# A change to a kernel

A Trainium2 kernel in Tile. Each change is traced through the code before it is run; then its result is given, and at the end why.

## The inputs

From the reference program:

~~~python
D_MODEL = 1024
BATCH = 1
SEQ = 512
DEPTH = 2
N_MIXERS = 2
N_POOL_LAYERS = (DEPTH + 1) // 2
N_MLA_LAYERS = DEPTH // 2
POOL_WINDOWS = (2, 4, 8, 16)
N_POOL_GROUPS = len(POOL_WINDOWS)
POOL_GROUP = D_MODEL // N_POOL_GROUPS
N_HEADS = D_MODEL // 128
QK_NOPE_DIM = 128
QK_ROPE_DIM = 64
V_HEAD_DIM = 128
Q_LORA_RANK = 3 * D_MODEL // 8
KV_LORA_RANK = D_MODEL // 8
QK_HEAD_DIM = QK_NOPE_DIM + QK_ROPE_DIM
ROPE_THETA = 10000.0
Q_BLOCK = 128
D_FF = ((8 * D_MODEL // 3 + 255) // 256) * 256
RMS_EPS = 1e-6
DEPTH_2 = 1
PLE_DIM = 256
D_MIX = D_MODEL
HEAD_DIM = 64
CONV_W = D_MIX // 4
CONV_K = 3
NSA_HEADS = 6
NSA_KV_HEADS = 2
NSA_GROUP = NSA_HEADS // NSA_KV_HEADS
NSA_W = NSA_HEADS * HEAD_DIM
NSA_KV_W = NSA_KV_HEADS * HEAD_DIM
CMP_BLOCK = 32
CMP_STRIDE = 16
SLC_BLOCK = 64
SLC_TOPK = 16
WIN = 512
FORCE_SCORE = 1e4
DIL_PAIRS = ((128, 1), (512, 4), (2048, 16))
DIL_HEADS_PER_PAIR = 2
DIL_HEADS = DIL_HEADS_PER_PAIR * len(DIL_PAIRS)
DIL_BLOCK = 128
def setup_inputs(seed=0):
    out = dict(first_inputs(seed))
    for name, value in second_inputs(seed + 1).items():
        if name != "x":
            out[name + "_2"] = value
    return out
def setup_inputs(seed=0):
    import zlib
    import numpy as np
    out = dict(_drawn_inputs(seed))
    spreads = {}
    factors = {'norm_mix': 3.482,
     'norm_ffn': 3.234,
     'norm_final': 8.878,
     'pool_scale': 3.473,
     'mla_q_norm': 8.0,
     'mla_kv_norm': 8.0,
     'conv_b_2': 78.855,
     'norm_mix_2': 5.715,
     'cmp_pe_2': 25.025,
     'p_2': 8.0,
     'cmp_w1_2': 3.026,
     'w_ple_gate_2': 8.0,
     'w_ple_proj_2': 8.0}
    for name, (base, spread) in spreads.items():
        noise = np.random.default_rng([zlib.crc32(name.encode()), seed]).standard_normal(out[name].shape)
        drawn = base * np.exp(spread * noise) if base else spread * noise
        out[name] = __import__('jax').numpy.asarray(drawn.astype(out[name].dtype))
    for name, factor in factors.items():
        out[name] = (out[name] * factor).astype(out[name].dtype)
    return out
~~~

## The kernel

This version passes the check below. Parts that the changes do not touch are left out, as marked.

~~~python
import itertools
import math
from contextlib import ExitStack, contextmanager
import numpy as np
import concourse.bass as bass
import concourse.tile as tile
from concourse import mybir
F32 = mybir.dt.float32
F32R = mybir.dt.float32r
I32 = mybir.dt.int32
AF = mybir.ActivationFunctionType
OP = mybir.AluOpType
AX = mybir.AxisListType.X
PSUM = bass.MemoryType.PSUM
RAW = 4
TMP = 4
T = 512
D = 1024
KT = D // 128
DFF = 2816
EPS = 1e-6
BIG = 1.0e30
POOL_WINDOWS = (2, 4, 8, 16)
R_MIX0, R_FFN0, R_MIX1, R_FFN1 = 0, 8, 16, 24
R_FIN, R_PSC, R_MIX2, R_QN, R_KVN, R_CW, R_CB, R_PE, R_END = 32, 40, 48, 56, 59, 60, 66, 68, 100
C_AB, C_AC, C_AH, C_AZ = 0, 256, 512, 768
C_NQ, C_KC, C_VC, C_KS, C_VS, C_KW, C_VW = 1024, 1408, 1536, 1664, 1792, 1920, 2048
C_NG, C_NZ, C_DQ, C_DK, C_DV, C_DZ = 2176, 2194, 2578, 2962, 3346, 3730
PT_OFF = {0: 0, 1: 512, 3: 896, 2: 1024}
def shape_constants():
# ... lines 31 to 37 left out
    same = (p[None, :] // 32 == p[:, None] // 32) & (p[None, :] <= p[:, None])
# ... lines 39 to 45 left out
    for v in range(2):
        for g, win in enumerate(POOL_WINDOWS):
            cnt = np.minimum(o + 1 + 128 * v, win).astype(np.float32)
            pool[:, v, g] = np.where((d >= 0) & (d < win), 1.0 / cnt[None, :], 0.0)
# ... lines 50 to 53 left out
    inv = np.tile(inv.astype(np.float32), 4).reshape(128, 1)
    c["tab"] = np.concatenate([ident, cm, prev, tri, dm2, cmpm.reshape(128, 128), inv], axis=1)
    return c
def gain_table(i):
    rows = [i["norm_mix"][0], i["norm_ffn"][0], i["norm_mix"][1], i["norm_ffn"][1], i["norm_final"], i["pool_scale"][0],
            i["norm_mix_2"][0], i["mla_q_norm"][0], i["mla_kv_norm"][0], i["conv_w_2"][0], i["conv_b_2"][0], i["cmp_pe_2"][0]]
    return np.ascontiguousarray(np.concatenate([np.asarray(r).reshape(-1, 128) for r in rows]).T)
def laid_out(inputs):
    a = {n: np.asarray(inputs[n]) for n in _INS}
    a["gains"] = gain_table(a)
    a["xT"] = a["x"][0].T
    a["pT"] = a["p_2"][0, 0].T
    for n, c in shape_constants().items():
        a["c_" + n] = c
    return {n: np.ascontiguousarray(v) for n, v in a.items()}
class Build:
    def __init__(self, tc, I, out, stop=None):
        self.tc, self.nc, self.I, self.out, self.stop = tc, tc.nc, I, out, stop
    def run(self):
        with ExitStack() as ctx:
# ... lines 74 to 76 left out
            first = ctx.enter_context(ExitStack())
            first.enter_context(self.banks_of("first", mm=6, t=2))
            with self.phase("p0"):
                self.pool_layer()
            if self.stop == "pool":
                return self.dump()
            with self.phase("rope"):
                self.outer = self.sb
                with self.phase("f0"):
                    self.ffn(0, R_MIX1, self.rope_tables)
                if self.stop == "ffn0":
                    return self.dump()
                self.mla(first)
            if self.stop == "mla":
                return self.dump()
            with self.phase("f1", mm=6, t=2):
                self.ffn(1, R_END)
            with self.phase("b2"):
                self.block2()
            with self.phase("tail", mm=4, s=2, t=2):
                self.tail()
    def dump(self):
        for m in range(KT):
            self.nc.sync.dma_start(self.out[m * 128:(m + 1) * 128, :], self.x[m])
    def storage(self):
        e = lambda name: self.stack_.enter_context(self.tc.tile_pool(name=name, bufs=1))
        self.cp = e("cp")
        self.xp = e("xp")
        self.ap = e("ap")
        self.wp = e("wp")
        self.sp = e("sp")
    @contextmanager
    def phase(self, name, **banks):
        with ExitStack() as c:
            old = self.sb, self.banks, self.ps
            self.sb = c.enter_context(self.tc.tile_pool(name=name, bufs=1, reuse_waits="tile"))
            if banks:
                c.enter_context(self.banks_of(name, **banks))
            yield
            self.sb, self.banks, self.ps = old
    @contextmanager
    def banks_of(self, name, **banks):
        old = self.banks, self.ps
        with self.tc.tile_pool(name=name + "ps", bufs=1, space=PSUM, reuse_waits="tile") as ps:
            self.banks, self.ps = banks, ps
            yield
            self.banks, self.ps = old
    sb = ps = banks = None
    acc = {}
    def g(self, tag, bufs=1, dt=F32, shape=(128, 512), name=None, pool=None):
        return (pool or self.sb).tile(list(shape), dt, name=name or tag, tag=tag, bufs=bufs)
    def small(self, name, n=1, bufs=2):
        return self.sp.tile([128, n], F32, name=name, tag=f"{name}{n}", bufs=bufs)
    def bank(self, tag, name):
        return self.ps.tile([128, 512], F32, name=name, tag=tag, bufs=self.banks[tag])
    def weight(self, loads, name, n=1024, eng=None):
        nc = self.nc
        raw = self.wp.tile([128, n], F32, name=name + "_raw", tag="raw", bufs=RAW)
        for view, src in loads:
            nc.sync.dma_start(view(raw), src)
        hi = self.wp.tile([128, n], F32R, name=name + "_hi", tag="whi", bufs=4)
        lo = self.wp.tile([128, n], F32R, name=name + "_lo", tag="wlo", bufs=4)
        nc.scalar.copy(hi, raw)
        (eng or nc.vector).tensor_tensor(lo, raw, hi.bitcast(F32), op=OP.subtract)
        return hi, lo
    def wcols(self, w, r0, nk, c0, nc_, name, eng=None):
        src = w[r0:r0 + nk * 128, c0:c0 + nc_].rearrange("(k p) c -> p k c", p=128)
        v = lambda t: t.rearrange("p (k c) -> p k c", k=nk)
        hi, lo = self.weight([(v, src)], name, nk * nc_, eng)
        return v(hi), v(lo)
    def mm3(self, ps, w, x, start, stop):
        mm = self.nc.tensor.matmul
        mm(ps, w[0], x[0], start=start, stop=False)
        mm(ps, w[0], x[1], start=False, stop=False)
        mm(ps, w[1], x[0], start=False, stop=stop)
    def split(self, src, pair, gain=None):
        nc = self.nc
        hi, lo = pair
        if gain is None:
            nc.scalar.copy(hi, src)
            nc.vector.tensor_tensor(lo, src, hi.bitcast(F32), op=OP.subtract)
        else:
            nc.scalar.activation(hi, src, AF.Copy, scale=gain)
            nc.vector.scalar_tensor_tensor(lo, src, gain, hi.bitcast(F32), op0=OP.mult, op1=OP.subtract)
        return hi, lo
    def pair(self, tag, bufs=1):
        return self.g(tag + "h", bufs, F32R), self.g(tag + "l", bufs, F32R)
    def act_pair(self, m):
        hi = self.ap.tile([128, 512], F32R, name=f"ahi{m}", tag="ahi", bufs=8)
        lo = self.ap.tile([128, 512], F32R, name=f"alo{m}", tag="alo", bufs=8)
        return hi, lo
    def gain(self, row, m=0):
        return self.gt[:, row + m:row + m + 1]
    def constants(self):
        nc, I = self.nc, self.I
        c = lambda shape, name, dt=F32: self.cp.tile(list(shape), dt, name=name)
# ... lines 173 to 181 left out
        self.x = [self.xp.tile([128, 512], F32, name=f"x{m}") for m in range(KT)]
        self.rbc = c([128, 512], "rbc")
    def late_constants(self):
        nc, I = self.nc, self.I
        c = lambda shape, name, dt=F32: self.cp.tile(list(shape), dt, name=name)
        tab = c([128, 1153], "tab")
        nc.sync.dma_start(tab, I["c_tab"])
        self.ident = tab[:, 0:128]
        self.cm = tab[:, 128:640]
        self.dm0 = tab[:, 640:896]
        self.dm2 = tab[:, 896:1024]
        self.cmpm = tab[:, 1024:1152].rearrange("p (b n) -> p b n", b=4)
        self.inv = tab[:, 1152:1153]
    def column_sums(self, ssq, name, t=None, ones=None):
        nc = self.nc
        t = self.bank("t", name + "_ps") if t is None else t
        for c in range(4):
            nc.tensor.matmul(t[:, c:c + 1], ssq[:, c * 128:(c + 1) * 128], self.ones if ones is None else ones, start=True, stop=True)
        return t[:, :4]
    def rstd(self, sums, n, name):
        nc = self.nc
        v = self.small(f"{name}_v", sums.shape[-1])
        nc.vector.tensor_scalar(v, sums, 1.0 / n, EPS, op0=OP.mult, op1=OP.add)
        return self.rsqrt(v, name), v
    def rsqrt(self, v, name):
        nc = self.nc
        y, e = (self.small(f"{name}_{q}", v.shape[-1]) for q in "ye")
        nc.scalar.activation(y, v, AF.Sqrt)
        nc.vector.reciprocal(y, y)
        nc.vector.tensor_tensor(e, y, v, op=OP.mult)
        nc.vector.scalar_tensor_tensor(e, e, -0.5, y, op0=OP.mult, op1=OP.mult)
        nc.vector.scalar_tensor_tensor(y, e, 1.5, y, op0=OP.add, op1=OP.mult)
        return y
    def spread_bank(self, cols, t):
        for c in range(4):
            self.nc.tensor.transpose(t[:, c * 128:(c + 1) * 128], cols[:, c:c + 1].to_broadcast([128, 128]), self.ident)
    def spread(self, cols, out):
        t = self.bank("t", "spread_ps")
        self.spread_bank(cols, t)
        self.nc.vector.tensor_copy(out, t)
        return out
    def accumulate(self, acc, sq):
        if acc is None:
            return sq
        self.nc.vector.tensor_tensor(acc, acc, sq, op=OP.add)
        return acc
    def boundary(self, m, row):
        if m == 0:
            self.acts = []
        self.acts.append(self.split(self.x[m], self.act_pair(m), self.gain(row, m)))
    def squares(self, m, tmp, row=None, eng=None):
        if m == 0:
            self.acc[row] = tmp()
        sq = tmp() if m else self.acc[row]
        if row is None:
            self.nc.scalar.activation(sq, self.x[m], AF.Square)
        else:
            self.nc.scalar.activation(sq, self.x[m], AF.Square, scale=self.gain(row, m))
        if m:
            (eng or self.nc.vector).tensor_tensor(self.acc[row], self.acc[row], sq, op=OP.add)
    def boundary_end(self, t=None):
        rcol, self.vcol = self.rstd(self.column_sums(self.acc[None], "bsum", t), D, "brstd")
        self.spread(rcol, self.rbc)
    def pool_layer(self):
        nc, I = self.nc, self.I
# ... lines 247 to 256 left out
        zr = self.wp.tile([128, 640], F32R, name="zr", tag="whi", bufs=4)
# ... lines 258 to 263 left out
        for k in range(4):
            ss = self.small("ss0")
            junk = self.wp.tile([128, 1024], F32, name="junk", tag="wlo", bufs=4)
# ... lines 267 to 292 left out
    def ffn(self, i, row, mid=None):
        nc, I = self.nc, self.I
        wg, wu, wd = I["ffn_w_gate"][i], I["ffn_w_up"][i], I["ffn_w_down"][i]
        acts, rbc = self.acts, self.rbc
        tb = self.bank("t", "bsum")
        def gate_up(c):
            res = []
            for w, nm in ((wg, "g"), (wu, "u")):
                b = [self.bank("mm", f"{nm}{i}_{c}_{j}") for j in range(2)]
                for kh in range(2):
                    blk = self.wcols(w, kh * 512, 4, c * 256, 256, f"w{nm}{i}_{c}_{kh}")
                    for k in range(4):
                        kk = kh * 4 + k
                        for j in range(2):
                            self.mm3(b[j], [a[:, k, j * 128:(j + 1) * 128] for a in blk], acts[kk], kk == 0, kk == 7)
                res.append(b)
                if c == 0 and nm == "u":
                    for m in range(KT):
                        self.squares(m, lambda: self.g("tmp", TMP))
                    self.boundary_end(tb)
            mids = []
            for j in range(2):
                t = self.g("gr", 3)
                nc.vector.tensor_tensor(t, res[0][j], rbc, op=OP.mult)
                nc.scalar.activation(t, t, AF.Silu)
                u = self.g("ur", 3)
                nc.vector.tensor_tensor(u, res[1][j], rbc, op=OP.mult)
                nc.vector.tensor_tensor(u, u, t, op=OP.mult)
                mids.append(self.split(u, self.pair("mid", 8)))
            return mids
        def down(k0, mids, last):
            n = len(mids)
            wcol = 1024 // n
            for q in range(1024 // wcol):
                blk = self.wcols(wd, k0 * 128, n, q * wcol, wcol, f"wd{i}_{k0}_{q}")
                for j in range(wcol // 128):
                    m = q * (wcol // 128) + j
                    ps = self.bank("mm", f"d{i}_{k0}_{m}")
                    for k in range(n):
                        self.mm3(ps, [a[:, k, j * 128:(j + 1) * 128] for a in blk], mids[k], k == 0, k == n - 1)
                    nc.vector.tensor_tensor(self.x[m], ps, self.x[m], op=OP.add)
                    if last:
                        self.boundary(m, row)
                        tmp = lambda: self.g("ur", 3) if m else self.g("gr", 3)
                        if i == 1: self.squares(m, tmp, None, nc.vector)
                        if i == 1:
                            self.squares(m, tmp, R_FIN, nc.gpsimd)
        pend = []
        for group in ((0,), (1, 2), (3, 4), (5, 6), (7, 8), (9, 10)):
            mids = []
            if group[0] == 5 and mid is not None:
                mid()
            for c in group:
                mids += gate_up(c)
            if pend:
                down(*pend, False)
            pend = (2 * group[0], mids)
        down(*pend, True)
    def rope_tables(self):
        nc, I = self.nc, self.I
        pi = self.g("gr", 3, I32)
        src = I["positions"]
# ... lines 355 to 380 left out
    def rotate(self, ps, cos, sin):
# ... lines 382 to 384 left out
        nc.vector.tensor_tensor(a, ps, cos, op=OP.mult)
# ... lines 386 to 392 left out
        return a
    def stack(self, src, h, tag, bufs, eng=None):
        nc = self.nc
        s = self.g(tag, bufs, F32R)
        own, oth = slice(64 * h, 64 * h + 64), slice(64 - 64 * h, 128 - 64 * h)
        nc.scalar.copy(s[own], src[own])
        (eng or nc.vector).tensor_tensor(s[oth], src[own], s[own].bitcast(F32), op=OP.subtract)
        return s
    def causal_probs(self, scores, name, coef=None, scale=None):
        nc = self.nc
        P = self.g("p", 2, shape=(128, 1280))
# ... lines 404 to 431 left out
        hi = self.g("pth", 2, F32R, (128, w_all))
        lo = self.g("ptl", 2, F32R, (128, w_all))
# ... lines 434 to 443 left out
    def causal_values(self, ps, v, pt, start, stop):
        for j in range(4):
            n = 512 - 128 * j
            self.mm3(ps[:, 128 * j:], v(j), [a[:, PT_OFF[j]:PT_OFF[j] + n] for a in pt], start and j == 0, stop and j == 3)
    def mla(self, first):
        nc, I = self.nc, self.I
        wdn, wuq, wukv, wo = I["mla_w_down"][0], I["mla_w_uq"][0], I["mla_w_ukv"][0], I["mla_w_o"][0]
        out = self.outer
        opair = lambda tag: (self.g(tag + "h", 1, F32R, pool=out), self.g(tag + "l", 1, F32R, pool=out))
        with self.phase("mlah"):
# ... lines 454 to 457 left out
            def down(c0):
                b = [self.bank("mm", f"dn{c0}_{j}") for j in range(2)]
                for kh in range(2):
                    blk = self.wcols(wdn, kh * 512, 4, c0, 256, f"wdn{c0}_{kh}")
                    for k in range(4):
                        kk = kh * 4 + k
                        for j in range(2):
                            self.mm3(b[j], [a[:, k, j * 128:(j + 1) * 128] for a in blk], acts[kk], kk == 0, kk == 7)
                return b
            def factor(sq, n, name):
                v = self.small(name + "_v", 4)
                self.column_sums(sq, name, tf[:, n:n + 4], self.third if n == 0 else self.ones)
                nc.vector.scalar_tensor_tensor(v, self.vcol, 128.0 * EPS, tf[:, n:n + 4], op0=OP.mult, op1=OP.add)
                nc.vector.tensor_scalar(v, v, 1.0 / 128.0, None, op0=OP.mult)
                return self.rsqrt(v, name)
            def sum_squares(m, ps, acc):
                cq[m] = self.split(ps, opair(f"cq{m}"), self.gain(R_QN, m))
                sq = tmp()
                nc.scalar.activation(sq, ps, AF.Square)
                return self.accumulate(acc, sq)
# ... lines 478 to 481 left out
            raw = self.wp.tile([128, 512], F32, name="wkr_raw", tag="raw", bufs=RAW)
            rv = raw.rearrange("p (k c) -> p k c", k=8)
            nc.sync.dma_start(rv, wdn[:, 512:576].rearrange("(k p) c -> p k c", p=128))
            wkr = self.wp.tile([128, 8, 128], F32R, name="wkr", tag="whi", bufs=4)
# ... lines 486 to 518 left out
            fq = self.cp.tile([128, 2, 4], F32, name="fq")
# ... lines 520 to 525 left out
            with self.banks_of("mla1", mm=3, o=1, s=2, t=2):
                next(heads, None)
    def mla_heads(self, wuq, wukv, wo, cq, ckv, kr, fq):
        nc = self.nc
        cos, sin = self.cos, self.sin
        heads, vals, rope, wkv, wqn = {}, {}, {}, {}, {}
        wq4 = wuq.rearrange("(k p) (h c) -> p k h c", p=128, c=192)
        def rope_pair(hp):
            if hp % 2 == 0:
                v = lambda t: t.rearrange("p (k h c) -> p k h c", k=3, h=4)
                loads = [((lambda t, k=k: v(t)[:, k]), wq4[:, k, 2 * hp:2 * hp + 4, 128:192]) for k in range(3)]
                self.wqr = [a.rearrange("p (k c) -> p k c", k=3) for a in self.weight(loads, f"wqr{hp}", 768, nc.gpsimd)]
            ps = self.bank("mm", f"qr{hp}")
            for k in range(3):
                self.mm3(ps, [a[:, k, (hp % 2) * 128:(hp % 2 + 1) * 128] for a in self.wqr], cq[k], k == 0, k == 2)
            qr = self.rotate(ps, cos, sin)
            for h in range(2):
                rope[2 * hp + h] = self.stack(qr, h, "qst", 4, nc.gpsimd)
        def weights(hp):
            v2 = lambda t: t.rearrange("p (k h c) -> p k h c", k=3, h=2)
            loads = [((lambda t, k=k: v2(t)[:, k]), wq4[:, k, 2 * hp:2 * hp + 2, 0:128]) for k in range(3)]
            wqn[hp] = [v2(a) for a in self.weight(loads, f"wqn{hp}", 768, nc.gpsimd)]
            wkv[hp] = self.weight([(lambda t: t, wukv[:, hp * 512:(hp + 1) * 512])], f"wkv{hp}", 512, nc.gpsimd)
        def value_pair(hp):
            wv = [a.rearrange("p (h c) -> p h c", h=2)[:, :, 128:256] for a in wkv[hp]]
            for c2 in range(2):
                ps = self.bank("mm", f"v{hp}{c2}")
                for c in range(2):
                    s = slice((2 * c2 + c) * 128, (2 * c2 + c + 1) * 128)
                    self.mm3(ps[:, c * 256:(c + 1) * 256].rearrange("p (h e) -> p h e", h=2), [a[:, s] for a in ckv], wv, True, True)
                vals[hp, c2] = self.split(ps, self.act_pair(f"v{hp}{c2}"))
        def query_key(h):
            hp, h2 = h // 2, h % 2
            ps = self.bank("mm", f"qn{h}")
            for k in range(3):
                self.mm3(ps, [a[:, k, h2] for a in wqn[hp]], cq[k], k == 0, k == 2)
            q = self.split(ps, self.pair("qn", 3))
            ps = self.bank("mm", f"kn{h}")
            self.mm3(ps, [a[:, h2 * 256:h2 * 256 + 128] for a in wkv[hp]], ckv, True, True)
            heads[h] = (rope.pop(h), q, self.split(ps, self.pair("kn", 3)))
        def attend(h):
            st, q, k_ = heads.pop(h)
            half = slice(64 * (h % 2), 64 * (h % 2) + 64)
            def scores(s, i, n):
                b = slice(i * 128, (i + 1) * 128)
                mm = nc.tensor.matmul
                mm(s, q[0][:, b], k_[0][:, :n], start=True, stop=False)
                mm(s, q[0][:, b], k_[1][:, :n], start=False, stop=False)
                mm(s, q[1][:, b], k_[0][:, :n], start=False, stop=False)
                mm(s, st[:, b], kr[0][:, :n], start=False, stop=False)
                mm(s, st[half, b], kr[1][half, :n], start=False, stop=True)
# ... lines 577 to 579 left out
            return self.split(ps, self.act_pair(f"o{h}"))
        def out_proj(k0, o, last):
            for q in range(4):
                blk = self.wcols(wo, k0 * 128, 4, q * 256, 256, f"wo{k0}_{q}")
                for j in range(2):
                    m = 2 * q + j
                    ps = self.bank("mm", f"wo{k0}_{m}")
                    for k in range(4):
                        self.mm3(ps, [a[:, k, j * 128:(j + 1) * 128] for a in blk], o[k], k == 0, k == 3)
                    nc.vector.tensor_tensor(self.x[m], ps, self.x[m], op=OP.add)
                    if last:
                        self.boundary(m, R_FFN1)
# ... lines 592 to 610 left out
    def boundary2_end(self):
        nc = self.nc
        t = self.bank("t", "fsum")
        self.column_sums(self.acc[None], "fsum", t=t[:, 0:4])
        self.column_sums(self.acc[R_FIN], "fsum2", t=t[:, 4:8])
        v = self.small("vv", 8)
        nc.vector.tensor_scalar(v, t[:, :8], 1.0 / D, None, op0=OP.mult)
        nc.vector.tensor_scalar(v[:, :4], v[:, :4], EPS, None, op0=OP.add)
        nc.vector.scalar_tensor_tensor(v[:, 4:], v[:, :4], EPS, v[:, 4:], op0=OP.mult, op1=OP.add)
        y = self.rsqrt(v, "frstd")
        self.spread(y[:, 4:], self.rbc)
        self.r1, self.r2 = y[:, :4], y[:, 4:]
    def norm_x(self):
        r1b = self.spread(self.r1, self.g("tmp", TMP))
        for k in range(KT):
            self.nc.vector.scalar_tensor_tensor(self.x[k], self.x[k], self.gain(R_FIN, k), r1b, op0=OP.mult, op1=OP.mult)
    def proj(self, segs, name):
        w = self.I["w_in_2"][0]
        b, blks = [], []
        ncol = 128 * len(segs)
        for kh in range(2):
            loads = []
            nk = 4
            view = lambda t: t.rearrange("p (k c) -> p k c", k=nk)
            rows = w[kh * 512:(kh + 1) * 512]
            if len(segs) == 2 and not isinstance(segs[0], tuple) and segs[1] == segs[0] + 128:
                loads.append((view, rows[:, segs[0]:segs[0] + 256].rearrange("(k p) c -> p k c", p=128)))
            else:
                for j, s in enumerate(segs):
                    parts = s if isinstance(s, tuple) else (s,)
                    wd = 128 // len(parts)
                    for q, c0 in enumerate(parts):
                        o = j * 128 + q * wd
                        loads.append(((lambda t, o=o, wd=wd: view(t)[:, :, o:o + wd]), rows[:, c0:c0 + wd].rearrange("(k p) c -> p k c", p=128)))
            blks.append([view(a) for a in self.weight(loads, f"{name}w{kh}", nk * ncol)])
        for j in range(len(segs)):
            b.append(self.bank("mm", f"{name}_{j}"))
            for k in range(8):
                self.mm3(b[j], [a[:, k % 4, j * 128:(j + 1) * 128] for a in blks[k // 4]], self.acts[k], k == 0, k == 7)
        return b
    def scaled(self, ps, tag="tmp", bufs=TMP, by=None, pool=None):
        t = self.g(tag, bufs, pool=pool)
        self.nc.vector.tensor_tensor(t, ps, self.rbc if by is None else by, op=OP.mult)
        return t
    def silu2(self, ps, tag):
        t = self.scaled(ps, tag, 1, pool=self.outer)
        th = self.g("tmp", TMP)
        self.nc.scalar.activation(th, t, AF.Tanh, scale=0.5)
        self.nc.vector.scalar_tensor_tensor(t, th, 1.0, t, op0=OP.add, op1=OP.mult)
        return t
    def keys(self, kf, tag, bufs=1):
        nc = self.nc
        kd = []
        lo = self.g(tag + "l", bufs, F32R)
        for h in range(2):
            s = slice(64 * h, 64 * h + 64)
            o = slice(64 - 64 * h, 128 - 64 * h)
            t = self.g(f"{tag}{h}", bufs, F32R)
            nc.scalar.copy(t[s], kf[s])
            nc.scalar.copy(t[o], kf[s])
            nc.vector.tensor_tensor(lo[s], kf[s], t[s].bitcast(F32), op=OP.subtract)
            kd.append(t)
        return kd, lo
    def values(self, vf, tag, bufs=1):
        nc = self.nc
        t = self.bank("t", tag + "_t")
        for b in range(4):
            nc.tensor.transpose(t[:, b * 128:(b + 1) * 128], vf[:, b * 128:(b + 1) * 128], self.ident)
        tv = t.rearrange("p (b h e) -> p b h e", b=4, h=2)
        hi = self.g(tag + "h", bufs, F32R, (128, 4, 192))
        lo = self.g(tag + "l", bufs, F32R, (128, 4, 192))
        for a in (hi, lo):
            nc.vector.tensor_copy(a[:, :, 64:128], self.zeros[:, :].unsqueeze(1).to_broadcast([128, 4, 64]))
        for h in range(2):
            s = slice(128 * h, 128 * h + 64)
            nc.scalar.copy(hi[:, :, s], tv[:, :, h])
            nc.vector.tensor_tensor(lo[:, :, s], tv[:, :, h], hi[:, :, s].bitcast(F32), op=OP.subtract)
        return hi, lo
    def branch_gates(self):
# ... lines 690 to 692 left out
        raw = self.wp.tile([128, 144], F32, name="wng_raw", tag="raw", bufs=RAW)
        nc.sync.dma_start(v(raw), w[:, C_NG:C_NG + 18].rearrange("(k p) c -> p k c", p=128))
        wg = self.wp.tile([128, 8, 36], F32R, name="wng", tag="whi", bufs=4)
        nc.scalar.copy(wg[:, :, :18], v(raw))
        nc.vector.tensor_tensor(wg[:, :, 18:], v(raw), wg[:, :, :18].bitcast(F32), op=OP.subtract)
        ps = self.bank("mm", "ng")
# ... lines 699 to 711 left out
        gates = self.cp.tile([128, 4, 18], F32, name="gates")
        nc.vector.tensor_tensor(gates, tv[:, :, 0], self.r2.unsqueeze(2).to_broadcast([128, 4, 18]), op=OP.mult)
        g2 = self.cp.tile([128, 4, 18], F32, name="gates2")
# ... lines 715 to 719 left out
    def compressed(self, qfs):
        nc, I = self.nc, self.I
# ... lines 722 to 745 left out
        h1s = self.cp.tile([128, 62], F32, name="h1s")
        th = self.cp.tile([128, 62], F32, name="h1t")
# ... lines 748 to 752 left out
        w2 = self.cp.tile([128, 64], F32, name="w2")
        nc.sync.dma_start(w2, I["cmp_w2_2"][0].rearrange("v h e -> (v h) e"))
        kcf = self.cp.tile([128, 32], F32, name="kcf")
# ... lines 756 to 760 left out
        vcf = self.cp.tile([128, 128], F32, name="vcf")
# ... lines 762 to 792 left out
        nc.vector.reciprocal(den, den)
        dv = den.rearrange("p (b r g) -> p b r g", b=4, r=3)
        for r in range(3):
            nc.vector.tensor_tensor(dv[:, :, r], dv[:, :, r], gv[:, :, r, :, 0], op=OP.mult)
        nc.vector.tensor_tensor(pch, pch, den.unsqueeze(2).to_broadcast([128, 24, 32]), op=OP.mult)
        pcx, pcy = self.g("qf", 3), self.g("qf", 3)
        t = self.bank("t", "pcx_t")
        for b4 in range(4):
# ... lines 801 to 807 left out
    def short_conv(self):
        nc = self.nc
        b = self.proj([C_AC, C_AC + 128], "ac")
        us = [self.scaled(b[j]) for j in range(2)]
        b = self.proj([C_AH, C_AH + 128], "ah")
        ys = []
        for j in range(2):
            u = us[j]
            ah = self.scaled(b[j])
            nc.vector.tensor_tensor(u, ah, u, op=OP.mult)
            y = self.g(f"ya{j}", pool=self.outer)
            nc.vector.tensor_scalar(y, u, self.gain(R_CW, 4 + j), self.gain(R_CB, j), op0=OP.mult, op1=OP.add)
            nc.vector.scalar_tensor_tensor(y[:, 1:], u[:, :511], self.gain(R_CW, 2 + j), y[:, 1:], op0=OP.mult, op1=OP.add)
            nc.vector.scalar_tensor_tensor(y[:, 2:], u[:, :510], self.gain(R_CW, j), y[:, 2:], op0=OP.mult, op1=OP.add)
            ys.append(y)
        b = self.proj([C_AB, C_AB + 128], "ab")
        for j in range(2):
            t = self.scaled(b[j])
            nc.vector.scalar_tensor_tensor(ys[j], ys[j], 0.5, t, op0=OP.mult, op1=OP.mult)
        b = self.proj([C_AZ, C_AZ + 128], "az")
        for j in range(2):
            z = self.scaled(b[j])
            th = self.g("tmp", TMP)
            nc.scalar.activation(th, z, AF.Tanh, scale=0.5)
            nc.vector.scalar_tensor_tensor(z, th, 1.0, z, op0=OP.add, op1=OP.mult)
            nc.vector.tensor_tensor(ys[j], ys[j], z, op=OP.mult)
        return ys
    def perm(self, a, gi):
        if gi == 0:
            return a
        if gi == 1:
            return a.rearrange("p (l r) -> p r l", r=4)
        return a.rearrange("p (l g r) -> p g r l", g=4, r=4)
    def plain(self, a, gi):
        if gi == 0:
            return a
        if gi == 1:
            return a.rearrange("p (r l) -> p r l", r=4)
        return a.rearrange("p (g r l) -> p g r l", g=4, r=4)
    def dilated_inputs(self, gi):
        nc = self.nc
        def permuted(ps, by):
            t = self.g("tmp", TMP)
            nc.vector.tensor_tensor(self.plain(t, gi), self.perm(ps, gi), self.perm(by, gi), op=OP.mult)
            return t
        b = self.proj([C_DQ + 128 * gi, C_DK + 128 * gi], f"dqk{gi}")
        qf = permuted(b[0], self.rq)
        qs = [self.stack(qf, h, "dqs", 4) for h in range(2)]
        keys = self.keys(permuted(b[1], self.rbc), "dk", 2)
        b = self.proj([C_DV + 128 * gi], f"dv{gi}")
        return qs, keys, self.values(permuted(b[0], self.rbc), "dv", 2)
    def dilated(self, gi, inputs, num):
        nc = self.nc
        qs, (kd, klo), vv = inputs
        mt = self.cp.tile([128, 4, 2], F32, name=f"dm{gi}")
        dt = self.cp.tile([128, 4, 2], F32, name=f"dd{gi}")
        o = self.bank("o", f"do{gi}")
        for h in range(2):
            hs = slice(64 * h, 64 * h + 64)
            P = self.g("p", 2, shape=(128, 896))
            def score(out_, i, k0, n):
                bq = slice(i * 128, (i + 1) * 128)
                nc.tensor.matmul(out_, qs[h][:, bq], kd[h][:, k0:k0 + n], start=True, stop=False)
                nc.tensor.matmul(out_, qs[h][hs, bq], klo[hs, k0:k0 + n], start=False, stop=True)
            if gi == 0:
                offs, w = [0, 128, 384, 640], [128, 256, 256, 256]
                for i in range(4):
                    n = w[i]
                    s = self.bank("s", f"ds{gi}{h}{i}")
                    score(s[:, :n], i, max(i - 1, 0) * 128, n)
                    mask = self.dm0
                    nc.vector.tensor_tensor_reduce(P[:, offs[i]:offs[i] + n], s[:, :n], mask[:, 256 - n:], op0=OP.add, op1=OP.min,
                                                   scale=1.0, scalar=3.0e38, accum_out=mt[:, i, h:h + 1])
            else:
                offs, w = [0, 128, 256, 384], [128] * 4
                s = self.bank("s", f"ds{gi}{h}")
                mask = self.cm[:, 384:] if gi == 1 else self.dm2
                for i in range(4):
                    c = slice(i * 128, (i + 1) * 128)
                    score(s[:, c], i, i * 128, 128)
                for i in range(4):
                    c = slice(i * 128, (i + 1) * 128)
                    nc.vector.tensor_tensor_reduce(P[:, c], s[:, c], mask, op0=OP.add, op1=OP.min,
                                                   scale=1.0, scalar=3.0e38, accum_out=mt[:, i, h:h + 1])
            for i in range(4):
                pv = P[:, offs[i]:offs[i] + w[i]]
                nc.scalar.activation(pv, pv, AF.Exp, bias=mt[:, i, h:h + 1], scale=-1.0, accum_out=dt[:, i, h:h + 1])
            if gi == 0:
                pt = self.transpose_split([[(0, 0, 0), (0, 1, 0), (1, 1, 1), (1, 2, 0)], [(2, 2, 1), (2, 3, 0), (3, 3, 1)]], P, offs, f"d{gi}{h}", 896)
            else:
                pt = self.transpose_split([[(i, i, 0) for i in range(4)]], P, offs, f"d{gi}{h}", 896)
            for j in range(4):
                vj = [a[:, j, 64 * h:64 * h + 128] for a in vv]
                step, n = (256, 256 if j < 3 else 128) if gi == 0 else (128, 128)
                ov, pj = o[:, j * 128:j * 128 + n], [a[:, j * step:j * step + n] for a in pt]
                first, last = h == 0 and j == 0, h == 1 and j == 3
                cuts = ((0, 128), (128, 256)) if n == 256 and h == 0 and j else ((0, n),)
                for c0, c1 in cuts:
                    nc.tensor.matmul(ov[:, c0:c1], vj[0], pj[0][:, c0:c1], start=first, stop=False)
                nc.tensor.matmul(ov, vj[0], pj[1], start=False, stop=False)
                nc.tensor.matmul(ov, vj[1], pj[0], start=False, stop=last)
        nc.scalar.copy(self.perm(num, gi), self.plain(o, gi))
        return num, mt, dt
    def dilated_merge(self, st, zd):
        nc = self.nc
        def broadcast(cols, gi, tag, bufs=1):
            e = self.g("bcast", 2, shape=(128, 4, 2, 64))
            nc.vector.tensor_copy(e, cols.unsqueeze(3).to_broadcast([128, 4, 2, 64]))
            t = self.bank("t", "bcast_t")
            for b4 in range(4):
                nc.tensor.transpose(t[:, b4 * 128:(b4 + 1) * 128], e[:, b4].rearrange("p h e -> p (h e)"), self.ident)
            o = self.g(tag, bufs)
            nc.scalar.copy(self.perm(o, gi), self.plain(t, gi))
            return o
        mb = [broadcast(st[gi][1], gi, f"mb{gi}") for gi in range(3)]
        M = self.g("M")
        nc.vector.tensor_tensor(M, mb[0], mb[1], op=OP.min)
        nc.vector.tensor_tensor(M, M, mb[2], op=OP.min)
        acc = None
        for gi in range(3):
            nc.vector.tensor_tensor(mb[gi], mb[gi], M, op=OP.subtract)
            nc.scalar.activation(mb[gi], mb[gi], AF.Exp, scale=-1.0)
            db = broadcast(st[gi][2], gi, "db", 3)
            nc.vector.tensor_tensor(db, db, mb[gi], op=OP.mult)
            acc = self.accumulate(acc, db)
        nc.vector.reciprocal(acc, acc)
        for gi in range(3):
            nc.vector.tensor_tensor(mb[gi], mb[gi], acc, op=OP.mult)
            nc.vector.tensor_tensor(zd[gi], st[gi][0], zd[gi], op=OP.mult)
            nc.vector.scalar_tensor_tensor(zd[gi], zd[gi], 0.5, mb[gi], op0=OP.mult, op1=OP.mult)
        return zd
    def block2(self):
        nc, I = self.nc, self.I
        self.outer = self.sb
        st = []
        with self.phase("nsa", mm=3, o=1, s=2, t=2):
            self.boundary2_end()
            self.rq = self.g("rq", pool=self.outer)
            nc.vector.tensor_scalar(self.rq, self.rbc, -(64.0 ** -0.5), None, op0=OP.mult)
            yb, zd, ya = self.sparse_attention()
            self.norm_x()
        with self.phase("dil", mm=3, o=1, s=2, t=2):
            num = [self.g(f"num{gi}") for gi in range(3)]
            with self.phase("dil1"):
                tasks = [self.dilated_inputs(gi) for gi in range(2)]
                st.append(self.dilated(0, tasks[0], num[0]))
                tasks.append(self.dilated_inputs(2))
                st.append(self.dilated(1, tasks[1], num[1]))
                st.append(self.dilated(2, tasks[2], num[2]))
            with self.phase("dil2"):
                yc = self.dilated_merge(st, zd)
        with self.phase("wout", mm=6, t=2):
            self.mix_out(ya, yb, yc)
    def sparse_attention(self):
        nc = self.nc
        nz_seg = [(C_NZ + 64 * r, C_NZ + 64 * (3 + r)) for r in range(3)]
        nq_seg = [(C_NQ + 64 * r, C_NQ + 64 * (3 + r)) for r in range(3)]
        qst, qfs = {}, []
        for r0, segs in ((0, nq_seg[:2]), (2, [nq_seg[2], C_KS])):
            b = self.proj(segs, f"nq{r0}")
            for j in range(2):
                if segs[j] is C_KS:
                    ks = self.keys(self.scaled(b[j]), "ks")
                else:
                    qf = self.scaled(b[j], "qf", 3, self.rq)
                    qfs.append(qf)
                    for gq in range(2):
                        qst[r0 + j, gq] = self.stack(qf, gq, f"nqs{r0 + j}{gq}", 1)
        cmp_ = self.compressed(qfs)
        next(cmp_)
        gates = self.branch_gates()
        b = self.proj([C_VS, C_KW], "vskw")
        vs = self.values(self.scaled(b[0]), "vs")
        kw = self.keys(self.scaled(b[1]), "kw")
        next(cmp_)
        b = self.proj([C_VW], "vw")
        vw = self.values(self.scaled(b[0]), "vw")
        pcx, pcy, vcf = cmp_.send(gates)
        def heads(r):
            o = self.bank("o", f"no{r}")
            cs = slice(64 * (r % 2), 64 * (r % 2) + 64)
            src = pcx if r < 2 else pcy
            nc.tensor.matmul(o, vcf[cs], src[cs], start=True, stop=False)
            for gq in range(2):
                hs = slice(64 * gq, 64 * gq + 64)
                for br, ((kd, klo), vv) in enumerate(((ks, vs), (kw, vw))):
                    def scores(s, i, n):
                        bq = slice(i * 128, (i + 1) * 128)
                        nc.tensor.matmul(s, qst[r, gq][:, bq], kd[gq][:, :n], start=True, stop=False)
                        nc.tensor.matmul(s, qst[r, gq][hs, bq], klo[hs, :n], start=False, stop=True)
                    pt = self.causal_probs(scores, f"n{r}{gq}{br}", lambda i: gates[:, i, (gq * 3 + r) * 3 + 1 + br:(gq * 3 + r) * 3 + 2 + br])
                    self.causal_values(o, lambda j: [a[:, j, 64 * gq:64 * gq + 128] for a in vv], pt, False, gq == 1 and br == 1)
            return o
        def gated(o, z):
            nc.vector.scalar_tensor_tensor(z, o, 0.5, z, op0=OP.mult, op1=OP.mult)
        b = self.proj(nz_seg[:2], "nz01")
        zn = [self.silu2(b[j], f"zn{j}") for j in range(2)]
        gated(heads(0), zn[0])
        b = self.proj([nz_seg[2], C_DZ], "nz2dz0")
        zn.append(self.silu2(b[0], "zn2"))
        zd = [self.silu2(b[1], "zd0")]
        gated(heads(1), zn[1])
        b = self.proj([C_DZ + 128, C_DZ + 256], "dz12")
        zd += [self.silu2(b[j], f"zd{j + 1}") for j in range(2)]
        gated(heads(2), zn[2])
        ya = self.short_conv()
        return zn, zd, ya
    def mix_out(self, ya, yb, yc):
        nc = self.nc
        wo = self.I["w_out_2"][0]
        rows = [[0], [128], [256, 448], [320, 512], [384, 576], [640], [768], [896]]
        ys = [self.split(y, self.act_pair(n)) for n, y in enumerate(ya + yb + yc)]
        for grp in range(2):
            for q in range(4):
                v = lambda t: t.rearrange("p (k c) -> p k c", k=4)
                loads = []
                for k in range(4):
                    rr = rows[grp * 4 + k]
                    n = 128 // len(rr)
                    for a_, r0 in enumerate(rr):
                        loads.append(((lambda t, k=k, a_=a_, n=n: v(t)[a_ * n:(a_ + 1) * n, k]), wo[r0:r0 + n, q * 256:(q + 1) * 256]))
                blk = [v(a) for a in self.weight(loads, f"wout{grp}_{q}")]
                for j in range(2):
                    m = 2 * q + j
                    ps = self.bank("mm", f"wout{grp}_{m}")
                    for k in range(4):
                        self.mm3(ps, [a[:, k, j * 128:(j + 1) * 128] for a in blk], ys[grp * 4 + k], k == 0, k == 3)
                    nc.vector.tensor_tensor(self.x[m], ps, self.x[m], op=OP.add)
    def tail(self):
        nc, I = self.nc, self.I
        hs = [self.split(self.x[m], self.act_pair(m)) for m in range(KT)]
        pt = []
        for k in range(2):
            pr = self.g(f"pr{k}")
            nc.sync.dma_start(pr, I["pT"][k * 128:(k + 1) * 128])
            pt.append(self.split(pr, self.pair(f"pT{k}")))
        gf = []
        for h in range(2):
            t = self.g(f"gfin{h}")
            src = I["norm_final_2"]
            nc.sync.dma_start(t, bass.AP(tensor=src.tensor, offset=src.offset + h * 512, ap=[[0, 128], [1, 512]]))
            gf.append(t)
        ss = self.cp.tile([128, 4, 2], F32, name="fss")
        outs = {}
        def token_chunk(c, h, gb, wp, last):
            tok = slice(c * 128, (c + 1) * 128)
            pb = self.bank("s", f"pb{h}{c}")
            for k in range(2):
                self.mm3(pb, [a[:, tok] for a in pt[k]], [a[:, k] for a in wp], k == 0, k == 1)
            tb = self.bank("t", f"tb{h}{c}")
            for k in range(4):
                nc.tensor.transpose(tb[:, k * 128:(k + 1) * 128], self.x[4 * h + k][:, tok], self.ident)
            gb = gb() if callable(gb) else gb
            sg = self.g("sg", 3)
            nc.scalar.activation(sg, gb, AF.Tanh, scale=0.5)
            if last:
                warm = self.small("warm")
# ... lines 1065 to 1073 left out
        def finish(chunks):
            c0, n = chunks[0], len(chunks)
            ms = self.small("fms", n)
            nc.vector.tensor_tensor(ms, ss[:, c0:c0 + n, 0], ss[:, c0:c0 + n, 1], op=OP.add)
            r, _ = self.rstd(ms, D, "fr")
            for c in chunks:
                for h in range(2):
                    o = outs[c, h]
                    if h == 0:
                        nc.scalar.activation(o, o, AF.Copy, scale=r[:, c - c0:c - c0 + 1])
                    else:
                        nc.vector.tensor_scalar(o, o, r[:, c - c0:c - c0 + 1], None, op0=OP.mult)
                    nc.sync.dma_start(self.out[0, c * 128:(c + 1) * 128, h * 512:(h + 1) * 512], o)
        def half(h):
            wp = self.wcols(I["w_ple_proj_2"][0], 0, 2, h * 512, 512, f"wpp{h}")
            blk = [self.wcols(I["w_ple_gate_2"][0], k2 * 256, 2, h * 512, 512, f"wpg{h}_{k2}") for k2 in range(4)]
            return wp, lambda k: [a[:, k % 2] for a in blk[k // 2]]
        wp, wg = half(0)
        gb = [self.bank("mm", f"gb0{c}") for c in range(4)]
        for k in range(KT):
            for c in range(4):
                self.mm3(gb[c], [a[:, c * 128:(c + 1) * 128] for a in hs[k]], wg(k), k == 0, k == 7)
        for c in range(4):
            token_chunk(c, 0, gb[c], wp, False)
        wp, wg = half(1)
        for c in range(4):
            def gates():
                b = self.bank("mm", f"gb1{c}")
                for k in range(KT):
                    self.mm3(b, [a[:, c * 128:(c + 1) * 128] for a in hs[k]], wg(k), k == 0, k == 7)
                return b
            token_chunk(c, 1, gates, wp, c == 3)
            if c == 2:
                finish([0, 1, 2])
        finish([3])
_INS = ["x", "positions", "norm_mix", "norm_ffn", "norm_final", "pool_w", "pool_scale", "mla_w_down", "mla_q_norm",
        "mla_w_uq", "mla_kv_norm", "mla_w_ukv", "mla_w_o", "ffn_w_gate", "ffn_w_up", "ffn_w_down", "p_2",
        "norm_mix_2", "w_in_2", "conv_w_2", "conv_b_2", "cmp_pe_2", "cmp_w1_2", "cmp_w2_2", "w_out_2", "w_ple_gate_2",
        "w_ple_proj_2", "norm_final_2"]
def kernel(**inputs):
    import concourse.bacc as bacc
# ... lines 1115 to 1117 left out
    for name, a in laid_out(inputs).items():
        key = f"in_{name}_dram"
        arrays[key] = a
        views[name] = nc.dram_tensor(key, a.shape, mybir.dt.from_np(a.dtype), kind="ExternalInput").ap()
    out = nc.dram_tensor("out_0_dram", (1, T, D), F32, kind="ExternalOutput").ap()
    with tile.TileContext(nc, schedule_with_timeline_sim=True) as tc:
        Build(tc, views, out).run()
    r = run_bass_kernel_spmd(nc, [arrays], core_ids=[0])
    return r.results[0]["out_0_dram"]
~~~

## The check

Each version is built for the chip and then run in the instruction-level simulator with its race detector on. The run must end, and the outputs must be finite and agree with the reference within bounds. A version can fail by a data race, a semaphore race, a deadlock, NaN or inf, wrong values, a read of memory that it has not written, or a refusal by the build. The simulator fills memory that was never written with NaN and refuses most reads of bytes that still belong to an earlier tile. Tile gives a tile its slot at its first write; tiles of one tag take their slots in the order in which the code first writes them, while other ready work may be reordered; a deadlock over slots is found when the kernel is built.

## Change 1, to the kernel above

~~~diff
--- before.py
+++ after.py
@@ -91,10 +91,11 @@
                 return self.dump()
             with self.phase("f1", mm=6, t=2):
                 self.ffn(1, R_END)
-            with self.phase("b2"):
-                self.block2()
-            with self.phase("tail", mm=4, s=2, t=2):
-                self.tail()
+            with self.banks_of("b2", mm=3, o=1, s=2, t=2):
+                with self.phase("b2"):
+                    self.block2()
+                with self.phase("tail"):
+                    self.tail()
     def dump(self):
         for m in range(KT):
             self.nc.sync.dma_start(self.out[m * 128:(m + 1) * 128, :], self.x[m])
@@ -129,13 +130,12 @@
         return self.sp.tile([128, n], F32, name=name, tag=f"{name}{n}", bufs=bufs)
     def bank(self, tag, name):
         return self.ps.tile([128, 512], F32, name=name, tag=tag, bufs=self.banks[tag])
-    def weight(self, loads, name, n=1024, eng=None):
+    def weight(self, loads, name, n=1024, eng=None, pair=None):
         nc = self.nc
         raw = self.wp.tile([128, n], F32, name=name + "_raw", tag="raw", bufs=RAW)
         for view, src in loads:
             nc.sync.dma_start(view(raw), src)
-        hi = self.wp.tile([128, n], F32R, name=name + "_hi", tag="whi", bufs=4)
-        lo = self.wp.tile([128, n], F32R, name=name + "_lo", tag="wlo", bufs=4)
+        hi, lo = pair or [self.wp.tile([128, n], F32R, name=f"{name}_{q}", tag="w" + q, bufs=4) for q in ("hi", "lo")]
         nc.scalar.copy(hi, raw)
         (eng or nc.vector).tensor_tensor(lo, raw, hi.bitcast(F32), op=OP.subtract)
         return hi, lo
@@ -847,15 +847,15 @@
     def dilated_inputs(self, gi):
         nc = self.nc
         def permuted(ps, by):
-            t = self.g("tmp", TMP)
+            t = self.g("tmp", 3)
             nc.vector.tensor_tensor(self.plain(t, gi), self.perm(ps, gi), self.perm(by, gi), op=OP.mult)
             return t
         b = self.proj([C_DQ + 128 * gi, C_DK + 128 * gi], f"dqk{gi}")
         qf = permuted(b[0], self.rq)
-        qs = [self.stack(qf, h, "dqs", 4) for h in range(2)]
-        keys = self.keys(permuted(b[1], self.rbc), "dk", 2)
+        qs = [self.stack(qf, h, "dqs", 6) for h in range(2)]
+        keys = self.keys(permuted(b[1], self.rbc), "dk", 3)
         b = self.proj([C_DV + 128 * gi], f"dv{gi}")
-        return qs, keys, self.values(permuted(b[0], self.rbc), "dv", 2)
+        return qs, keys, self.values(permuted(b[0], self.rbc), "dv", 3)
     def dilated(self, gi, inputs, num):
         nc = self.nc
         qs, (kd, klo), vv = inputs
@@ -940,24 +940,21 @@
         nc, I = self.nc, self.I
         self.outer = self.sb
         st = []
-        with self.phase("nsa", mm=3, o=1, s=2, t=2):
+        with self.phase("nsa"):
             self.boundary2_end()
             self.rq = self.g("rq", pool=self.outer)
             nc.vector.tensor_scalar(self.rq, self.rbc, -(64.0 ** -0.5), None, op0=OP.mult)
             yb, zd, ya = self.sparse_attention()
             self.norm_x()
-        with self.phase("dil", mm=3, o=1, s=2, t=2):
+        with self.phase("dil"):
             num = [self.g(f"num{gi}") for gi in range(3)]
             with self.phase("dil1"):
-                tasks = [self.dilated_inputs(gi) for gi in range(2)]
-                st.append(self.dilated(0, tasks[0], num[0]))
-                tasks.append(self.dilated_inputs(2))
-                st.append(self.dilated(1, tasks[1], num[1]))
-                st.append(self.dilated(2, tasks[2], num[2]))
+                tasks = [self.dilated_inputs(gi) for gi in range(3)]
+                for gi in range(3):
+                    st.append(self.dilated(gi, tasks[gi], num[gi]))
             with self.phase("dil2"):
                 yc = self.dilated_merge(st, zd)
-        with self.phase("wout", mm=6, t=2):
-            self.mix_out(ya, yb, yc)
+        self.mix_out(ya + yb + yc)
     def sparse_attention(self):
         nc = self.nc
         nz_seg = [(C_NZ + 64 * r, C_NZ + 64 * (3 + r)) for r in range(3)]
@@ -1012,26 +1009,26 @@
         gated(heads(2), zn[2])
         ya = self.short_conv()
         return zn, zd, ya
-    def mix_out(self, ya, yb, yc):
+    def mix_out(self, y):
         nc = self.nc
         wo = self.I["w_out_2"][0]
         rows = [[0], [128], [256, 448], [320, 512], [384, 576], [640], [768], [896]]
-        ys = [self.split(y, self.act_pair(n)) for n, y in enumerate(ya + yb + yc)]
-        for grp in range(2):
-            for q in range(4):
-                v = lambda t: t.rearrange("p (k c) -> p k c", k=4)
+        ys = [self.split(a, self.act_pair(n)) for n, a in enumerate(y)]
+        for k0, nk, wc in ((0, 5, 128), (5, 3, 256)):
+            for q in range(1024 // wc):
+                v = lambda t: t.rearrange("p (k c) -> p k c", k=nk)
                 loads = []
-                for k in range(4):
-                    rr = rows[grp * 4 + k]
+                for k in range(nk):
+                    rr = rows[k0 + k]
                     n = 128 // len(rr)
                     for a_, r0 in enumerate(rr):
-                        loads.append(((lambda t, k=k, a_=a_, n=n: v(t)[a_ * n:(a_ + 1) * n, k]), wo[r0:r0 + n, q * 256:(q + 1) * 256]))
-                blk = [v(a) for a in self.weight(loads, f"wout{grp}_{q}")]
-                for j in range(2):
-                    m = 2 * q + j
-                    ps = self.bank("mm", f"wout{grp}_{m}")
-                    for k in range(4):
-                        self.mm3(ps, [a[:, k, j * 128:(j + 1) * 128] for a in blk], ys[grp * 4 + k], k == 0, k == 3)
+                        loads.append(((lambda t, k=k, a_=a_, n=n: v(t)[a_ * n:(a_ + 1) * n, k]), wo[r0:r0 + n, q * wc:(q + 1) * wc]))
+                blk = [v(a) for a in self.weight(loads, f"wout{k0}_{q}", nk * wc)]
+                for j in range(wc // 128):
+                    m = q * (wc // 128) + j
+                    ps = self.bank("mm", f"wout{k0}_{m}")
+                    for k in range(nk):
+                        self.mm3(ps, [a[:, k, j * 128:(j + 1) * 128] for a in blk], ys[k0 + k], k == 0, k == nk - 1)
                     nc.vector.tensor_tensor(self.x[m], ps, self.x[m], op=OP.add)
     def tail(self):
         nc, I = self.nc, self.I
@@ -1085,11 +1082,13 @@
                         nc.vector.tensor_scalar(o, o, r[:, c - c0:c - c0 + 1], None, op0=OP.mult)
                     nc.sync.dma_start(self.out[0, c * 128:(c + 1) * 128, h * 512:(h + 1) * 512], o)
         def half(h):
-            wp = self.wcols(I["w_ple_proj_2"][0], 0, 2, h * 512, 512, f"wpp{h}")
+            v = lambda t: t.rearrange("p (k c) -> p k c", k=2)
+            src = I["w_ple_proj_2"][0][:, h * 512:(h + 1) * 512].rearrange("(k p) c -> p k c", p=128)
+            wp = [v(a) for a in self.weight([(v, src)], f"wpp{h}", pair=[self.g(f"wpp{h}{q}", 1, F32R, (128, 1024)) for q in "hl"])]
             blk = [self.wcols(I["w_ple_gate_2"][0], k2 * 256, 2, h * 512, 512, f"wpg{h}_{k2}") for k2 in range(4)]
             return wp, lambda k: [a[:, k % 2] for a in blk[k // 2]]
         wp, wg = half(0)
-        gb = [self.bank("mm", f"gb0{c}") for c in range(4)]
+        gb = [self.bank("mm" if c < 3 else "o", f"gb0{c}") for c in range(4)]
         for k in range(KT):
             for c in range(4):
                 self.mm3(gb[c], [a[:, c * 128:(c + 1) * 128] for a in hs[k]], wg(k), k == 0, k == 7)
~~~

### Trace

1. Hunks in order.
 - `run`: one PSUM pool "b2" (mm=3, o=1, s=2, t=2) encloses phases "b2" and "tail". The tail's own mm=4, s=2, t=2 is gone.
 - `weight`: new argument `pair`; otherwise tags `"w" + q` with 4 slots.
 - `dilated_inputs`: "tmp" 4 to 3, "dqs" 4 to 6, "dk" and "dv" 2 to 3.
 - `block2`: the per-phase banks are removed, all three `dilated_inputs` run before the first `dilated`, and "wout" has no phase of its own.
 - `mix_out`: groups (0, 5, 128) and (5, 3, 256) replace two groups of four rows.
 - `half`: `wp` goes into tiles `wpp{h}h` and `wpp{h}l` of the tail's pool. `gb[3]` takes tag "o".

2. PSUM sizes. 3+1+2+2 = 8 banks of 2 KiB, and each tile is [128, 512] F32, which is one bank. The Trainium skill's PSUM page gives eight banks per partition. The "f1" pool (6+2) sits in its own `with` and closes before "b2" opens. Could `self.ps` be None in a phase without banks? `phase` only restores the saved values, and `banks_of` sets `self.banks, self.ps` before the yield, so "nsa", "dil" and "tail" inherit the pool. Every tag that printed code asks for there (mm, o, s, t) is a key. This closes.

3. `weight`. For `q` in ("hi", "lo") the tags are "whi" and "wlo", the same names that `zr`, `wkr` and `junk` use with bufs=4. With `pair` given, the non-empty list is truthy and unpacks to two F32R tiles of [128, 1024]. `nc.scalar.copy(hi, raw)` writes hi whole before `hi.bitcast(F32)` is read, and the subtraction writes lo whole. Both are SBUF operands, legal for ScalarE and VectorE.

4. `dilated_inputs` slots. "dqs": gi=0 takes tiles 1-2, gi=1 takes 3-4, gi=2 takes 5-6, so six slots hold all. "dk0", "dk1", "dkl", "dvh" and "dvl" each get one tile per gi, three in all, so none has to wait for a `dilated` that comes later in the code. "tmp" gets three tiles per gi (q, k, v). The fourth, gi=1's q, waits for the two `stack` calls on gi=0's q. These read only `qf` and write free "dqs" slots, so no cycle forms.

5. Banks in that sequence. For gi=0 `proj` takes two "mm" banks and then one. gi=1's first pair reuses banks whose readers are `permuted` on VectorE, waiting on nothing later than themselves. "t" is taken by `values` for gi 0, 1, 2, with copies and subtractions freeing each bank. "o" has one slot: do0 is freed by `nc.scalar.copy(self.perm(num, gi), ...)` before do1's first write. `transpose_split` is partly left out; its inputs and tags are unchanged. Could a held "s" bank block? Its reader is the `tensor_tensor_reduce` into P, which needs only a P slot. No cycle.

6. Contents of the new tiles. `keys` writes t[s] and t[o] whole and lo[s] for both h; `values` writes columns 64:128 from zeros, then 0:64 and 128:192. Every byte that `dilated` reads is written under its own gi through `tasks[gi]`. This holds for gi=0, 1 and 2.

7. Space in "dil1", in bytes. num 6144, dqs 12288, dk 18432, dv 18432, tmp 6144, P 7168, pth and ptl 14336 if `w_all` is the 896 passed in: 82944. The "nsa" phase lies on the same base (cp, xp, ap, wp, sp and the "b2" tiles): qf 6144, tmp 8192, ks and kw 12288, vs and vw 12288, nqs 12288, p/pth/ptl 30720: 81920. Does the new phase overflow by exceeding that by 1024?
 `compressed` allocates in "nsa" too, under tags already in that sum. Its `pch`, seen as [128, 24, 32], is 3072 bytes per partition, and its allocation is in left-out lines.
 The base is ap 32768, xp 16384, wp 49152 and b2 18432 (rq, zn, zd, ya): 116736. With 82944 this is 199680. The limit is about 208 KiB, leaving about 13100 for cp and sp. Printed cp tiles are tab 4612, rbc 2048, gain table near 400 and small ones near 2 KiB, about 9 KiB. sp holds tags of a few columns. The hidden constants keep the total from being exact, but what is printed fits, with a few KiB spare. A residual risk remains.

8. `mix_out`, group (0, 5, 128): q runs 0..7, n = 640, view [128, 5, 128]. For k=2 the rows [256, 448] give n=64, filling partitions 0:64 and 64:128 from `wo[256:320]` and `wo[448:512]`. One matmul group per q, m = q, k from 0 to 4, stop at 4.
 Group (5, 3, 256): q runs 0..3, n = 768, rows 640, 768, 896, m = 2q+j, `ys[5..7]`, stop at k=2. Is `nk` bound late in `v`? The views are called inside `weight` in the same trip, and `blk` is built before the loop moves, so the value is right. The two groups cover `ys` 0..7 once, and each x[m] is added twice, as sums that complete the product.

9. Order of `y`. `sparse_attention` returns zn, zd, ya, unpacked as `yb, zd, ya`; `ya + yb + yc` is 2+3+3 = 8 tiles, matching `rows`. ya and yb live in the "b2" pool, yc is `zd`, also outer, so all outlive "dil". `act_pair(0..7)` reuse slots of `self.acts`, whose last reader is `proj("dv2")`, earlier in the code.

10. Slots on entry to the tail. hs[m] needs x[m] final and ys[m]'s slot. ys[0..4] are freed after group 0, ys[5..7] after the last trip of group 1, which does not read hs. No loop of waits. The tail's SBUF overlaps the closed "b2" pool, and `reuse_waits="tile"` names the wait.

11. `half`. src is [256, 512] seen as [128, 2, 512], matching `v(raw)`; `wp` is [hi, lo] views, and `token_chunk` slices `a[:, k]` to [128, 512]. Tags wpp0h, wpp0l, wpp1h, wpp1l come to 16 KiB, in a phase that has given up the 18 KiB of "b2" and all of "dil". The four gate blocks now fill exactly the four "whi"/"wlo" slots. half(1)'s blocks wait for the gb0 matmuls, which depend on nothing in half(1).

12. Tail banks. gb00..gb02 fill "mm", gb03 takes "o" after do2's copy has freed it. Four distinct banks, so the interleaved start flags do not clear one another; the PSUM page puts the clearing at one 2 KiB bank. gb10 reuses gb00's bank after chunk 0's reads, gb11 and gb12 likewise, and gb13 reuses gb10's. Chunk c needs "s" and "t", two each, freed by its own reads in the partly hidden `token_chunk`. No printed line makes chunk 0 wait on chunk 3.

13. Weighing. Indices, slots and banks close. The riskiest new item is the larger "dil1" footprint, closed by the sum in step 7 save for hidden constants. Next comes `gb[3]` on "o", closed by the copy into `num`. The forecast is that the version builds, runs and agrees with the reference.

Verdict before the run: it passes the check (chance of passing: 83 in 100).

### Result

The version passed the check.

## Why change 1 passed

A near version deadlocked:

~~~text
DeadlockException: Deadlock detected!
Tile wpg1_3_hi_10502 (needed by I-10504, InstTensorCopy from kernel.py::140) is waiting for a slot of tag 'whi' of pool 'wp' (bufs=4); all of that tag's slots are held by wpg1_0_hi_10484, wpg1_1_hi_10490, wpg1_2_hi_10496, wpp1_hi_10478.
Tile pb12_10596 (needed by I-10597, InstMatmult from kernel.py::150) is waiting for a slot of tag 's' of pool 'b2ps' (bufs=2); all of that tag's slots are held by pb10_10506, pb11_10551.
Tile tb12_10603 (needed by I-10604, InstMatmult from kernel.py::1057) is waiting for a slot of tag 't' of pool 'b2ps' (bufs=2); all of that tag's slots are held by tb10_10513, tb11_10558.
[cut]
~~~

From that version to this one:

~~~diff
--- before.py
+++ after.py
@@ -131,11 +131,10 @@
     def bank(self, tag, name):
         return self.ps.tile([128, 512], F32, name=name, tag=tag, bufs=self.banks[tag])
-    def weight(self, loads, name, n=1024, eng=None):
+    def weight(self, loads, name, n=1024, eng=None, pair=None):
         nc = self.nc
         raw = self.wp.tile([128, n], F32, name=name + "_raw", tag="raw", bufs=RAW)
         for view, src in loads:
             nc.sync.dma_start(view(raw), src)
-        hi = self.wp.tile([128, n], F32R, name=name + "_hi", tag="whi", bufs=4)
-        lo = self.wp.tile([128, n], F32R, name=name + "_lo", tag="wlo", bufs=4)
+        hi, lo = pair or [self.wp.tile([128, n], F32R, name=f"{name}_{q}", tag="w" + q, bufs=4) for q in ("hi", "lo")]
         nc.scalar.copy(hi, raw)
         (eng or nc.vector).tensor_tensor(lo, raw, hi.bitcast(F32), op=OP.subtract)
@@ -1084,5 +1083,7 @@
                     nc.sync.dma_start(self.out[0, c * 128:(c + 1) * 128, h * 512:(h + 1) * 512], o)
         def half(h):
-            wp = self.wcols(I["w_ple_proj_2"][0], 0, 2, h * 512, 512, f"wpp{h}")
+            v = lambda t: t.rearrange("p (k c) -> p k c", k=2)
+            src = I["w_ple_proj_2"][0][:, h * 512:(h + 1) * 512].rearrange("(k p) c -> p k c", p=128)
+            wp = [v(a) for a in self.weight([(v, src)], f"wpp{h}", pair=[self.g(f"wpp{h}{q}", 1, F32R, (128, 1024)) for q in "hl"])]
             blk = [self.wcols(I["w_ple_gate_2"][0], k2 * 256, 2, h * 512, 512, f"wpg{h}_{k2}") for k2 in range(4)]
             return wp, lambda k: [a[:, k % 2] for a in blk[k // 2]]
~~~

The place most likely to break was `half(1)`. In the near version `wcols` put `wpp1` and four `wpg1` blocks, five tiles, on "whi" with four slots. The message shows that `wpg1_3_hi` waits while `wpp1_hi` and `wpg1_0` to `wpg1_2` hold the tag. `wpp1` is read by `pb12` and `pb13`, but `pb12` waits for an "s" slot held by `pb10` and `pb11`. Those are likely released by `token_chunk` lines (partly left out) that need finished gates, and `gb10` needs `wpg1_3` at k = 6 and 7. That closes the cycle.

The five tiles also stand in the kernel before the change. There `mm=4` likely protected them: `gb10` to `gb13` can each run k = 0 and 1, which frees `wpg1_0` for `wpg1_3`. With `mm=3`, `gb13` has no bank until `gb10` is read, so `wpg1_0` stays held (inferred; the message is cut).

Here `pair=[self.g(f"wpp{h}{q}", 1, F32R, (128, 1024)) for q in "hl"]` takes `wpp` off the tags. Four gate blocks fill four slots, so `gb10` finishes, its readers run, and the rest follows. The rule, from code and message: a tag's slots must cover the tiles live until a result that needs the next one, and that next one too.

On a chip. No chip run of this version is shown, and a pass in the simulator leaves that open.

The trace in hindsight. Step 11 decided it with "exactly the four "whi"/"wlo" slots", and step 12's bank reuse completes it. Neither weighed that going from `mm=4` to `mm=3` removes the early release of `wpg1_0`, so the step 13 ranking, led by the "dil1" footprint and `gb[3]` on "o", missed the riskiest place. The result settles the step 7 doubt about hidden `cp` constants and the step 5 doubt about `transpose_split`. Steps 5, 7 and 12 rested partly on left-out lines, and step 10 on how `reuse_waits` acts.

To carry over. When a change cuts the PSUM slots of a tag, count the weight tiles that must stay live until the accumulations needing them finish: fewer accumulators open at once can stop a weight slot from being freed early.
